# A change to a kernel

A Trainium2 kernel in raw Bass. Each change is traced through the code before it is run; then its result is given, and at the end why.

## The inputs

From the reference program:

~~~python
D_MODEL = 1024
BATCH = 1
SEQ = 512
DEPTH = 1
DEC_BATCH = 8
DEC_SEQ = 4
PAST_LEN = 1024
PAGE_SIZE = 128
HEAD_DIM = 64
ATTN_WIDTH = D_MODEL // 2
N_HEADS = ATTN_WIDTH // HEAD_DIM
N_KV = 2
GROUP = N_HEADS // N_KV
KV_WIDTH = N_KV * HEAD_DIM
CONV_WIDTH = D_MODEL - ATTN_WIDTH
CONV_K = 31
CMP_LEN = 32
CMP_STRIDE = 16
CMP_HIDDEN = 256
SEL_BLOCK = 64
TOP_N = 16
WINDOW = 512
N_BUCKETS = 32
MAX_DISTANCE = 128
Q_BLOCK = 64
PEER_HEADS = 8
PEER_DQ = 256
N_KEYS = 128
N_EXPERTS = N_KEYS * N_KEYS
PEER_TOPK = 16
PEER_BLOCK = 256
FORCE_SCORE = 1.0e4
EPS = 1e-6
SPLIT_SIZES = (ATTN_WIDTH, KV_WIDTH, KV_WIDTH, KV_WIDTH, KV_WIDTH, KV_WIDTH, KV_WIDTH, 3 * N_HEADS, 2 * CONV_WIDTH)
IN_COLS = sum(SPLIT_SIZES)
kernel_name = 'hymba_nsa_conformer_peer_step'
~~~

The reference program's inputs, by name, type and shape:

~~~text
x_prompt: float32 [1, 512, 1024]
x_sample: float32 [8, 4, 1024]
c_prompt: float32 [1, 1024]
c_sample: float32 [8, 1024]
cache_cmp_kv: float32 [1, 80, 128, 2, 2, 64]
cache_sel_kv: float32 [1, 80, 128, 2, 2, 64]
cache_win_kv: float32 [1, 8, 512, 2, 2, 64]
state_conv: float32 [1, 8, 30, 512]
page_table: int32 [8, 8]
rel_bias: float32 [32, 8]
w_ada: float32 [1, 1024, 6144]
b_ada: float32 [1, 6144]
norm1: float32 [1, 1024]
w_in: float32 [1, 1024, 2328]
q_norm: float32 [1, 64]
k_norm: float32 [1, 3, 64]
cmp_pe: float32 [1, 2, 32, 64]
cmp_w1: float32 [1, 2, 2048, 256]
cmp_b1: float32 [1, 2, 256]
cmp_w2: float32 [1, 2, 256, 64]
cmp_b2: float32 [1, 2, 64]
conv_w: float32 [1, 31, 512]
conv_b: float32 [1, 512]
conv_ln_g: float32 [1, 512]
conv_ln_b: float32 [1, 512]
attn_out_norm: float32 [1, 512]
conv_out_scale: float32 [1, 512]
w_out: float32 [1, 1024, 1024]
norm2: float32 [1, 1024]
peer_q: float32 [1, 1024, 2048]
peer_keys: float32 [1, 8, 2, 128, 128]
expert_u: float32 [1, 16384, 1024]
expert_v: float32 [1, 16384, 1024]
~~~

## The kernel

This version passes the check below. Parts that the changes do not touch are left out, as marked.

~~~python
from contextlib import ExitStack
import numpy as np
import concourse.bass as bass
from concourse import mybir
ALU = mybir.AluOpType
ACT = mybir.ActivationFunctionType
AX = mybir.AxisListType.X
F32 = mybir.dt.float32
I32 = mybir.dt.int32
U32 = mybir.dt.uint32
P = 128
D = 1024
KD = D // P
# ... lines 14 to 25 left out
CW = D - AW
# ... lines 27 to 30 left out
TILES = 5
PT = SEQ // P
TOK = SEQ + NS
# ... lines 34 to 39 left out
PH = 8
NK = 128
TK = 16
NEG = -1.0e30
# ... lines 44 to 53 left out
def span(ap, axis, n):
    out = ap.unsqueeze(axis)
    shape = list(out.shape)
    shape[axis] = n
# ... lines 58 to 60 left out
        self.eng, self.sem, self.n = eng, sem, 0
# ... lines 62 to 65 left out
def shape_constants():
    part = np.arange(P)
    ident = np.eye(P, dtype=np.float32)
    b4, g, t = part // 32, part // 16 % 2, part % 4
    same = (b4[:, None] == b4) & (g[:, None] == g) & (t[:, None] == t)
    other = np.zeros((P, 2, NB), np.float32)
    for hi in range(2):
        other[:, hi] = np.where(np.arange(NB)[None] == (b4 + 4 * hi)[:, None], 0.0, NEG)
    iota = np.tile(np.arange(32, dtype=np.float32), (P, 1))
    pick = np.zeros((P, P + NS), np.float32)
# ... lines 76 to 78 left out
    consts = np.concatenate([ident, same.astype(np.float32), other.reshape(P, -1), iota, pick], axis=1)
    dist = DMAX - np.arange(OHW)
    n = np.maximum(dist, 0)
    nf = np.maximum(n, 1).astype(np.float32)
    large = 16 + (np.log(nf / np.float32(16)) / np.float32(np.log(8.0)) * 16).astype(np.int32)
    bucket = np.where(n < 16, n, np.minimum(large, BUCKETS - 1))
    onehot = np.zeros((BUCKETS + 2, OHW), np.float32)
    onehot[bucket[dist >= 0], np.nonzero(dist >= 0)[0]] = 1.0
# ... lines 87 to 91 left out
class Env:
    def __init__(self, nc, ctx, io):
        self.nc, self.ctx, self.sems = nc, ctx, []
# ... lines 95 to 116 left out
        self.conv_b = io["conv_b"]
        self.conv_ln_g = io["conv_ln_g"]
        self.conv_ln_b = io["conv_ln_b"]
        self.attn_out_norm = io["attn_out_norm"]
        self.conv_out_scale = io["conv_out_scale"]
        self.w_out = io["w_out"]
# ... lines 123 to 130 stand in the diff
        self.y_sample = io["y_sample"]
        self.new_cmp_prompt = io["new_cmp_prompt"]
        self.new_sel_prompt = io["new_sel_prompt"]
        self.new_win_prompt = io["new_win_prompt"]
        self.new_conv_prompt = io["new_conv_prompt"]
        self.new_cmp_sample = io["new_cmp_sample"]
# ... lines 137 to 139 left out
    def sem(self, name):
        handle = self.nc.alloc_semaphore(name=name)
        self.sems.append(handle)
        return handle
# ... lines 144 to 147 left out
    def sb(self, name, shape, dt=F32, ctx=None):
        return (ctx or self.ctx).enter_context(self.nc.sbuf_tensor(name, shape, dt))
def keep(e):
# ... lines 151 to 153 left out
    e.ident = e.consts[:, C_ID:C_ID + P]
# ... lines 155 to 158 left out
def stage_ada(e):
    nc = e.nc
    with ExitStack() as ctx:
        NW = 12
        craw = e.sb("craw", [9, D], ctx=ctx)
        cexp = e.sb("cexp", [9, D], ctx=ctx)
# ... lines 165 to 167 left out
        norms = e.sb("norms", [P, 2, D], ctx=ctx)
# ... lines 169 to 176 left out
        s_w = [e.sem(f"w_ada_loaded{i}") for i in range(3)]
# ... lines 178 to 194 left out
        with nc.Block() as block:
            @block.sync
            def _(sp):
# ... lines 198 to 200 left out
                sp.dma_start(norms[:, 0, :], e.norm1.to_broadcast([P, D])).then_inc(s_in, 16)
                sp.dma_start(norms[:, 1, :], e.norm2.to_broadcast([P, D])).then_inc(s_in, 16)
# ... lines 203 to 205 left out
                for n in range(NW):
                    if n >= 3:
                        sp.wait_ge(s_mm, n - 2)
                    sp.dma_start(w[:, n % 3], w_ada[:, :, n * 512:(n + 1) * 512]).then_inc(s_w[n % 3], 16)
                    if n >= 3:
                        sp.wait_ge(s_mod, n - 2)
                    sp.dma_start(bada[:, n % 3], e.b_ada[:, n * 512:(n + 1) * 512].to_broadcast([9, 512])
                                 ).then_inc(s_w[n % 3], 16)
            @block.gpsimd
            def _(pool):
                for h in range(H):
# ... lines 217 to 219 left out
                    src = bass.AP(e.skew.tensor, h * P * TW + P - 1, [[TW - 1, P], [1, 512]])
# ... lines 221 to 223 left out
            def _(act):
                act.wait_ge(s_in, 80)
                nc.scalar.activation(cexp[:], craw[:], ACT.Exp, scale=-1.0).then_inc(s_ce, 1)
            @block.tensor
            def _(pe):
                pe.wait_ge(s_c, 1)
                for k in range(KD):
                    last = nc.tensor.transpose(e.bank[0][:, k * 9:(k + 1) * 9], craw[:, k * P:(k + 1) * P],
                                               e.ident[0:9, 0:9])
# ... lines 233 to 243 left out
                for n in range(NW):
                    pe.wait_ge(s_w[n % 3], 32 * (n // 3 + 1))
# ... lines 246 to 274 left out
            def _(dve):
# ... lines 276 to 281 left out
                nc.vector.tensor_tensor(craw[:], craw[:], cexp[:], ALU.mult).then_inc(s_c, 1)
# ... lines 283 to 289 left out
                def keep_spread(n):
                    m, half = n // 2, n % 2
                    for s in range(2):
# ... lines 293 to 297 left out
                        if m in (1, 4):
                            ins = nc.vector.scalar_tensor_tensor(dst, src, 1.0,
                                                                 norms[0:r, m // 4, half * 512:(half + 1) * 512],
                                                                 ALU.add, ALU.mult)
# ... lines 302 to 304 left out
                for n in range(NW):
                    dve.wait_ge(s_mm, n + 1)
                    nc.vector.tensor_tensor(mod[:, n % 3], e.bank[n % 2][0:9, :],
                                            bada[:, n % 3], ALU.add).then_inc(s_mod, 1)
# ... lines 309 to 325 left out
                for hi in range(2):
                    nc.vector.tensor_tensor(e.bias_new[:, hi], span(e.bias_n4[:], 1, NB), span(other[:, hi], 2, DT),
                                            ALU.add).then_inc(s_bk, 1)
                dve.wait_ge(s_bk, NBIAS + 2)
def stage_project(e):
    nc = e.nc
    with ExitStack() as ctx:
        hT = e.sb("hT", [P, KD, TOK], ctx=ctx)
        xt = e.sb("x_tiles", [P, 2, D], ctx=ctx)
        ht = e.sb("h_tiles", [P, 2, D], ctx=ctx)
# ... lines 336 to 338 left out
        eb = e.sb("glu_exp", [P, 2, TOK], ctx=ctx)
# ... lines 340 to 344 left out
        s_w = [e.sem(f"w_in_loaded{i}") for i in range(2)]
# ... lines 346 to 368 left out
        with nc.Block() as block:
            @block.sync
            def _(sp):
                for i in range(2):
                    sp.dma_start(xt[0:rows(i), i], x_of[i]).then_inc(s_x[i], 16)
                for c in range(2):
                    sp.dma_start(w[:, c, :, 0:chunks[c][1]],
                                 w_in[:, :, chunks[c][0]:chunks[c][0] + chunks[c][1]]).then_inc(s_w[c], 16)
# ... lines 377 to 384 left out
                for c in range(2, 5):
                    if c - 2 < 3:
                        sp.wait_ge(s_z, 5 * (c - 1))
                    sp.dma_start(w[:, c % 2, :, 0:chunks[c][1]],
                                 w_in[:, :, chunks[c][0]:chunks[c][0] + chunks[c][1]]).then_inc(s_w[c % 2], 16)
# ... lines 390 to 407 left out
            def _(act):
                for i in range(TILES):
# ... lines 410 to 414 left out
                    nc.scalar.activation(ht[0:r, i % 2], xt[0:r, i % 2], ACT.Square,
                                         accum_out=ss[0:r, i:i + 1]).then_inc(s_sq, 1)
# ... lines 417 to 433 left out
                for ct in range(4):
# ... lines 435 to 437 left out
                    nc.scalar.activation(eb[:, ct % 2, 0:SEQ], e.bank[ct % 2][:], ACT.Exp, scale=-1.0)
                    nc.scalar.activation(eb[:, ct % 2, SEQ:], e.bank[2 + ct % 2][:, 0:NS], ACT.Exp,
                                         scale=-1.0).then_inc(s_ge, 1)
            @block.vector
            def _(dve):
                link = Chain(dve, s_hc)
                nc.vector.memset(e.convu[:, :, 0:CK - 1], 0.0)
                for i in range(TILES):
# ... lines 446 to 448 left out
                    nc.vector.tensor_scalar(rs[0:r, i:i + 1], ss[0:r, i:i + 1], 1.0 / D, EPS, ALU.mult,
                                            ALU.add).then_inc(s_var, 1)
                    dve.wait_ge(s_rs, i + 1)
                    link(nc.vector.reciprocal(rs[0:r, i:i + 1], rs[0:r, i:i + 1]))
                    link(nc.vector.scalar_tensor_tensor(ht[0:r, i % 2], xt[0:r, i % 2], rs[0:r, i:i + 1],
                                                        e.mods1[0:r, s, 1, :], ALU.mult, ALU.mult))
                    nc.vector.tensor_tensor(ht[0:r, i % 2], ht[0:r, i % 2], e.mods1[0:r, s, 0, :],
                                            ALU.add).then_inc(s_h, 1)
# ... lines 457 to 463 left out
                for ct in range(4):
                    dve.wait_ge(s_ge, ct + 1)
                    g = eb[:, ct % 2]
# ... lines 467 to 470 left out
                    nc.vector.tensor_tensor(e.convu[:, ct, CK - 1:SEQW], e.convu[:, ct, CK - 1:SEQW], g[:, 0:SEQ],
                                            ALU.mult)
                    v = conv_s[:, ct, :, CK - 1:]
                    nc.vector.tensor_tensor(v, v, g[:, SEQ:].rearrange("p (b t) -> p b t", b=NB),
                                            ALU.mult).then_inc(s_gu, 1)
# ... lines 476 to 482 left out
            def _(pe):
                for i in range(TILES):
# ... lines 485 to 488 left out
                    for k in range(KD):
                        last = nc.tensor.transpose(e.bank[2 * (i % 2) + k // 4][:, (k % 4) * r:(k % 4 + 1) * r],
                                                   ht[0:r, i % 2, k * P:(k + 1) * P], e.ident[0:r, 0:r])
                    last.then_inc(s_hT, 1)
                pe.wait_ge(s_cv, 64)
                for ct in range(4):
                    last = nc.tensor.transpose(e.bank[7][:, ct * 32:(ct + 1) * 32], cwr[:, ct * P:(ct + 1) * P],
                                               e.ident[0:CK + 1, 0:CK + 1])
                last.then_inc(s_cT, 1)
                pe.wait_ge(s_hk, TILES)
                for a in range(2):
                    for ct in range(4):
                        last = nc.tensor.transpose(e.bank[6 - 6 * a][:, ct * 120:(ct + 1) * 120],
                                                   hist[:, a, ct * P:(ct + 1) * P], e.ident[0:120, 0:120])
                    last.then_inc(s_cT, 1)
                for c in range(3):
                    pe.wait_ge(s_w[c % 2], 16 * (c // 2 + 1))
# ... lines 506 to 515 left out
                for c in range(2):
                    pe.wait_ge(s_w[(c + 3) % 2], 16 * ((c + 3) // 2 + 1))
# ... lines 518 to 535 left out
def stage_qk(e):
    nc = e.nc
    with ExitStack() as ctx:
# ... lines 539 to 550 left out
        s_ge = e.sem("gate_exp")
# ... lines 552 to 556 left out
        with nc.Block() as block:
# ... lines 558 to 596 left out
            def _(act):
                for i in range(TILES):
                    r = rows(i)
                    nc.scalar.activation(e.gates[0:r, i, :], e.z[0:r, i, NG * HD:ROWCOLS], ACT.Exp,
                                         scale=-1.0).then_inc(s_ge, 1)
# ... lines 602 to 633 left out
            def _(dve):
# ... lines 635 to 638 left out
                for i in range(TILES):
# ... lines 640 to 642 left out
                    nc.vector.tensor_scalar(gs[0:r, i, :], gs[0:r, i, :], 1.0 / HD, EPS, ALU.mult,
                                            ALU.add).then_inc(s_var, 1)
# ... lines 645 to 668 left out
            def _(pe):
                for i in range(TILES):
# ... lines 671 to 679 left out
                    nc.tensor.transpose(b1[:, r:2 * r], e.z[0:r, i, KW:KW + P], e.ident[0:r, 0:r]).then_inc(s_tr, 1)
def stage_compress(e):
# ... lines 682 to 687 left out
    with ExitStack() as ctx:
# ... lines 689 to 697 left out
        hb = e.sb("cmp_hidden_bias", [P, 2, 2], ctx=ctx)
# ... lines 699 to 705 left out
        s_w = [e.sem(f"cmp_weights_loaded_{c}") for c in "kv"]
# ... lines 707 to 728 left out
        with nc.Block() as block:
# ... lines 730 to 750 left out
            def _(act):
                act.dma_start(gain[:], e.k_norm[0, 0:1].to_broadcast([P, HD])).then_inc(s_w[0], 16)
                def load_weights(kv):
                    act.dma_start(per[0:16, kv, :], e.cmp_pe[0, kv].rearrange("(k s) d -> k (s d)", s=2)
                                  ).then_inc(s_w[kv], 16)
                    act.dma_start(per[16:18, kv, :], e.cmp_b1[0, kv:kv + 1].rearrange("o (a n) -> (o a) n", a=2)
                                  ).then_inc(s_w[kv], 16)
                    act.dma_start(w1[:], e.cmp_w1[0, kv].rearrange("(k p) n -> p k n", p=P)).then_inc(s_w[kv], 16)
                    act.dma_start(w2[:, kv], e.cmp_w2[0, kv].rearrange("(k p) n -> p k n", p=P)).then_inc(s_w[kv], 16)
                    act.dma_start(b2[:, kv], e.cmp_b2[0, kv:kv + 1].to_broadcast([P, HD])).then_inc(s_w[kv], 16)
                load_weights(0)
                for kv in range(2):
# ... lines 763 to 773 left out
                    for g in range(G):
                        for hh in range(2):
# ... lines 776 to 779 left out
                            nc.scalar.activation(hid[:, g, hh, NB * NC_S:], e.bank[5 + 2 * (j % 2)][:, 0:NC_P],
                                                 ACT.Gelu_apprx_tanh, bias=hb[:, kv, hh:hh + 1]).then_inc(s_hk, 1)
# ... lines 782 to 784 left out
            def _(pool):
                for slot in range(2):
                    pool.sem_inc(s_pk[slot], 1)
# ... lines 788 to 798 left out
            def _(dve):
                link = Chain(dve, s_ch)
                for kv in range(2):
# ... lines 802 to 810 left out
                    if kv == 1:
# ... lines 812 to 814 left out
                        nc.vector.tensor_scalar(csum[:], csum[:], 1.0 / HD, EPS, ALU.mult, ALU.add).then_inc(s_sq, 1)
                    dve.wait_ge(s_hb, kv + 1)
                    nc.vector.tensor_tensor(hb[:, kv], e.bank[6][:, 0:2], peT[:, kv, 16:18], ALU.add).then_inc(s_hbk, 1)
                    if kv == 0:
# ... lines 819 to 824 left out
                        nc.vector.tensor_tensor(crow[0:NC_P, 16:18, :],
                                                e.bank[2][0:NC_P, 0:P].rearrange("p (g d) -> p g d", d=HD),
                                                span(b2[0:NC_P, 0, :], 1, G), ALU.add).then_inc(s_ok, 1)
# ... lines 828 to 830 left out
                nc.vector.tensor_tensor(crow[:], crow[:], span(gain[0:NC_S, :], 1, NR), ALU.mult).then_inc(s_n, 1)
# ... lines 832 to 844 left out
            def _(pe):
                for kv in range(2):
# ... lines 847 to 860 left out
                    pe.wait_ge(s_w[kv], 96 if kv == 0 else 80)
                    nc.tensor.transpose(e.bank[7][:, 0:18], per[:, kv, :], e.ident[0:18, 0:18]).then_inc(s_pe, 1)
# ... lines 863 to 908 left out
def stage_prompt(e):
# ... lines 910 to 914 left out
    with ExitStack() as ctx:
# ... lines 916 to 935 left out
        with nc.Block(no_gpsimd_drain=True) as block:
            @block.gpsimd
            def _(pool):
                ct = 3
                src = e.convu[:, ct]
                nc.gpsimd.tensor_scalar(e.convo[:, ct], src[:, 0:CONVO], e.cw[:, ct, 0:1], e.cw[:, ct, CK:CK + 1],
                                        ALU.mult, ALU.add).then_inc(s_cv, 1)
                for k in range(1, CK):
# ... lines 944 to 948 left out
                    nc.gpsimd.tensor_tensor(e.convo[:, ct], e.convo[:, ct], tap[:, k % 2], ALU.add).then_inc(s_cv, 1)
            @block.scalar
            def _(act):
                for u, (qt, h, br) in enumerate(units):
# ... lines 953 to 956 left out
                    nc.scalar.activation(L[:, u % 3, 0:n], L[:, u % 3, 0:n], ACT.Exp, bias=nm[:, u % 3:u % 3 + 1],
                                         accum_out=den[:, qt % 2, br, h:h + 1]).then_inc(s_e, 1)
            @block.vector
            def _(dve):
# ... lines 961 to 984 left out
                def combine(qt):
# ... lines 986 to 997 left out
                    nc.vector.tensor_tensor(e.attn[:, qt], part[:, 0], part[:, 2], ALU.add).then_inc(s_c, 1)
                for u, (qt, h, br) in enumerate(units):
# ... lines 1000 to 1008 left out
                    nc.vector.tensor_tensor_reduce(out=L[:, u % 3, 0:n], in0=e.bank[u % 2][:, 0:n], in1=bias,
                                                   scale=1.0, scalar=NEG, op0=ALU.add, op1=ALU.max,
                                                   accum_out=m[:, u % 3:u % 3 + 1]).then_inc(s_l, 1)
                    dve.wait_ge(s_l, u + 1)
                    nc.vector.tensor_scalar(nm[:, u % 3:u % 3 + 1], m[:, u % 3:u % 3 + 1], NEG / 10, -1.0,
                                            ALU.max, ALU.mult).then_inc(s_m, 1)
# ... lines 1015 to 1062 left out
def stage_sample(e):
    nc = e.nc
    with ExitStack() as ctx:
# ... lines 1066 to 1103 left out
        with nc.Block(no_gpsimd_drain=True) as block:
# ... lines 1105 to 1117 left out
            def _(act):
                for hi in range(2):
# ... lines 1120 to 1133 left out
                    for q, l in enumerate((pc[:, 1:1 + NC_S], lsel, lwin)):
                        act.wait_ge(s_nm, 3 * hi + q + 1)
                        nc.scalar.activation(l, l, ACT.Exp, bias=st[:, 4 + q:5 + q],
                                             accum_out=st[:, d + q:d + q + 1]).then_inc(s_ex, 1)
            @block.vector
            def _(dve):
                link = Chain(dve, s_ch)
                iota = e.consts[:, C_IOTA:C_IOTA + NSEL]
                for hi in range(2):
# ... lines 1143 to 1154 left out
                    for c in range(2):
                        nc.vector.tensor_tensor(lsel[:, c * 512:(c + 1) * 512], SB[c][:],
                                                e.bias_s[:, c * 512:(c + 1) * 512], ALU.add)
                    link(nc.vector.tensor_tensor(lsel[:, PAST:], NBK[:, 0:NS],
                                                 e.bias_new[:, hi].rearrange("p b t -> p (b t)"), ALU.add))
# ... lines 1160 to 1162 left out
                    link(nc.vector.tensor_reduce(blk[:], pc[:, 0:4 * NSEL].rearrange("p (j c) -> p j c", c=4), AX,
                                                 ALU.add))
                    nc.vector.tensor_tensor(blk[:], blk[:], pc[:, 4:4 * NSEL + 1:4], ALU.add).then_inc(s_bs, 1)
# ... lines 1166 to 1169 left out
                    link(nc.vector.scalar_tensor_tensor(kk, imp, st[:, 13:14], iota[:, 1:NSEL - 2],
                                                        ALU.is_equal, ALU.mult))
                    link(nc.vector.tensor_reduce(st[:, 14:15], kk, AX, ALU.max))
                    link(nc.vector.tensor_scalar(dmask[:, 1:NSEL - 2], kk, st[:, 14:15], NEG, ALU.is_equal, ALU.mult))
                    old = lsel[:, 0:PAST].rearrange("p (j c) -> p j c", c=64)
                    link(nc.vector.tensor_tensor(old, old, span(dmask[:, 0:NSEL - 1], 2, 64), ALU.add))
# ... lines 1176 to 1178 left out
                    for q, l in ((1, lsel), (2, lwin)):
                        dve.wait_ge(s_ex, 3 * hi + q + 1)
                        link(nc.vector.reciprocal(st[:, 12 + q:13 + q], st[:, 8 + q:9 + q]))
                        link(nc.vector.tensor_tensor(st[:, 12 + q:13 + q], st[:, 12 + q:13 + q],
                                                     e.gates_s[:, hi, q:q + 1], ALU.mult))
# ... lines 1184 to 1211 left out
            def _(pe):
                pe.sem_inc(s_o, 1)
                for hi in range(2):
                    if hi:
                        pe.wait_ge(s_p, 3)
                    for b4 in range(4):
# ... lines 1218 to 1220 left out
                        for q in range(3):
# ... lines 1222 to 1226 left out
                            for i in range(4):
                                src = selr[:, b4, 4 * q + i, 0:P] if q < 2 else winr[:, b4, i, 0:P]
                                last = nc.tensor.transpose(e.bank[5 + j % 2][:, i * P:(i + 1) * P], src, e.ident)
# ... lines 1230 to 1243 left out
                    for a, src in enumerate(srcs):
# ... lines 1245 to 1248 left out
                        ins = nc.tensor.transpose(e.bank[5 + q % 2][0:n, a % 4 * P:(a % 4 + 1) * P], src, e.ident)
# ... lines 1250 to 1268 left out
                for h in range(H):
                    lo = h // R * HD
                    last = nc.tensor.transpose(e.bank[5 + h // R][0:NS, h % R * HD:(h % R + 1) * HD],
                                               oS[lo:lo + HD, h].rearrange("p a b t -> p (a b t)"),
                                               e.ident[lo:lo + HD, lo:lo + HD])
                last.then_inc(s_or, 1)
def stage_mix(e):
    nc = e.nc
    with ExitStack() as ctx:
        w = e.sb("w_out_sb", [P, KD, D], ctx=ctx)
        catT = e.sb("mix_transposed", [P, 2, KD, P], ctx=ctx)
        xt = e.sb("x_again", [P, 2, D], ctx=ctx)
# ... lines 1281 to 1285 left out
        s_w = e.sem("w_out_loaded")
# ... lines 1287 to 1308 left out
        with nc.Block(no_gpsimd_drain=True) as block:
            @block.sync
            def _(sp):
                for a, g in enumerate((e.attn_out_norm, e.conv_ln_g, e.conv_ln_b, e.conv_out_scale)):
                    sp.dma_start(gains[:, a], g.to_broadcast([P, CW])).then_inc(s_g, 16)
                sp.dma_start(w[:], e.w_out[0].rearrange("(k p) n -> p k n", p=P)).then_inc(s_w, 16)
# ... lines 1315 to 1318 left out
            def square(act, i):
                r = rows(i)
                act.wait_ge(s_x1, i + 1)
                nc.scalar.activation(e.tap[0:r].rearrange("p a n -> p (a n)")[:, 0:D], e.x1[0:r, i], ACT.Square,
                                     accum_out=st[0:r, i, 4:5]).then_inc(s_h2, 1)
# ... lines 1324 to 1326 left out
            def _(act):
                for i in range(TILES):
                    r = rows(i)
                    act.wait_ge(s_ct, i + 1)
                    nc.scalar.activation(conv[0:r, i], e.bank[i % 2][0:r, :], ACT.Copy,
                                         accum_out=st[0:r, i, 0:1]).then_inc(s_cy, 1)
                    act.wait_ge(s_yc, i + 1)
                    nc.scalar.activation(tmp[0:r, 0], conv[0:r, i], ACT.Square, accum_out=st[0:r, i, 2:3])
                    nc.scalar.activation(tmp[0:r, 1], e.attn[0:r, i], ACT.Square,
                                         accum_out=st[0:r, i, 3:4]).then_inc(s_sq, 1)
# ... lines 1337 to 1355 left out
            def _(dve):
# ... lines 1357 to 1361 left out
                for i in range(TILES):
# ... lines 1363 to 1367 left out
                    nc.vector.tensor_scalar(st[0:r, i, 2:4], st[0:r, i, 2:4], 1.0 / CW, EPS, ALU.mult,
                                            ALU.add).then_inc(s_vr, 1)
                    dve.wait_ge(s_rt, i + 1)
                    link(nc.vector.reciprocal(st[0:r, i, 2:4], st[0:r, i, 2:4]))
                    link(nc.vector.scalar_tensor_tensor(conv[0:r, i], conv[0:r, i], st[0:r, i, 2:3], gains[0:r, 1],
                                                        ALU.mult, ALU.mult))
                    nc.vector.scalar_tensor_tensor(e.attn[0:r, i], e.attn[0:r, i], st[0:r, i, 3:4], gains[0:r, 0],
                                                   ALU.mult, ALU.mult)
                    nc.vector.tensor_tensor(conv[0:r, i], conv[0:r, i], gains[0:r, 2], ALU.add).then_inc(s_cn, 1)
                for i in range(TILES):
                    r = rows(i)
                    dve.wait_ge(s_si, i + 1)
                    nc.vector.tensor_tensor(conv[0:r, i], conv[0:r, i], gains[0:r, 3], ALU.mult).then_inc(s_ca, 1)
                for i in range(TILES):
                    r, s = rows(i), int(i == PT)
                    dve.wait_ge(s_mm, i + 1)
                    for q in range(2):
                        c = slice(q * 512, (q + 1) * 512)
                        last = nc.vector.tensor_tensor(e.x1[0:r, i, c], e.bank[4 + 2 * (i % 2) + q][0:r, :],
                                                       e.mods[0:r, s, 0, c], ALU.mult)
                    link(last)
                    dve.wait_ge(s_x[i % 2], 16 * (i // 2 + 1))
                    nc.vector.tensor_tensor(e.x1[0:r, i], e.x1[0:r, i], xt[0:r, i % 2], ALU.add).then_inc(s_x1, 1)
                    dve.wait_ge(s_h2, i + 1)
                    nc.vector.tensor_scalar(st[0:r, i, 4:5], st[0:r, i, 4:5], 1.0 / D, EPS, ALU.mult,
                                            ALU.add).then_inc(s_v2, 1)
                    dve.wait_ge(s_r2, i + 1)
                    link(nc.vector.reciprocal(st[0:r, i, 4:5], st[0:r, i, 4:5]))
                    link(nc.vector.scalar_tensor_tensor(e.h2[0:r, i], e.x1[0:r, i], st[0:r, i, 4:5],
                                                        e.mods[0:r, s, 2], ALU.mult, ALU.mult))
                    nc.vector.tensor_tensor(e.h2[0:r, i], e.h2[0:r, i], e.mods[0:r, s, 1], ALU.add).then_inc(s_hd, 1)
            @block.tensor
            def _(pe):
                pe.wait_ge(s_cs, 1)
                for i in range(TILES):
# ... lines 1403 to 1405 left out
                    for ct in range(4):
                        src = e.convo[:, ct, i * P:(i + 1) * P] if i < PT else csm[:, ct]
                        last = nc.tensor.transpose(e.bank[i % 2][0:r, ct * P:(ct + 1) * P], src, e.ident)
                    last.then_inc(s_ct, 1)
                pe.wait_ge(s_cy, TILES)
                pe.wait_ge(s_w, 16)
# ... lines 1412 to 1421 left out
                for i in range(TILES):
# ... lines 1423 to 1426 left out
                    for k in range(KD):
                        src = e.attn[0:r, i, k * P:(k + 1) * P] if k < 4 else conv[0:r, i, (k - 4) * P:(k - 3) * P]
                        last = nc.tensor.transpose(e.bank[2 * (i % 2) + k // 4][:, k % 4 * r:(k % 4 + 1) * r], src,
                                                   e.ident[0:r, 0:r])
# ... lines 1431 to 1434 left out
def window(convo):
    ap = convo[:]
    pstep = ap.ap[0][0]
    return bass.AP(ap.tensor, ap.offset + SEQW, [[pstep, P], [CONVO, 4], [SMPW, NB], [1, DT]])
def stage_route(e):
    nc = e.nc
    HC = 2 * PH
    QW = 256
    NQ = HC * P // QW
    with ExitStack() as ctx:
# ... lines 1445 to 1461 left out
        with nc.Block(no_gpsimd_drain=True) as block:
# ... lines 1463 to 1504 left out
            def _(pe):
                for j in range(HC):
# ... lines 1507 to 1509 left out
                    nc.tensor.transpose(e.bank[4 + j // 4 % 2][:, j % 4 * P:(j % 4 + 1) * P], kr[:, j % 4],
                                        e.ident).then_inc(s_kt, 1)
                for i in range(TILES):
# ... lines 1513 to 1515 left out
                    for k in range(KD):
                        last = nc.tensor.transpose(e.bank[2 * (i % 2) + k // 4][:, k % 4 * r:(k % 4 + 1) * r],
                                                   e.h2[0:r, i, k * P:(k + 1) * P], e.ident[0:r, 0:r])
# ... lines 1519 to 1533 left out
                for i in range(TILES):
                    r = rows(i)
                    for q in range(4):
                        if i >= 1:
                            pe.wait_ge(s_sk[q % 2], 2 * (i - 1) + q // 2 + 1)
                        for a in range(4):
                            j = 4 * q + a
                            last = nc.tensor.matmul(e.bank[4 + q][0:r, a * P:(a + 1) * P], qT[:, j, i * P:i * P + r],
                                                    keysT[:, j], start=True, stop=True)
# ... lines 1543 to 1556 stand in the diff
        ix = e.sb("half_index", [P, HC, TK], U32, ctx=ctx)
        ixf = e.sb("half_index_f", [P, HC, TK], ctx=ctx)
        cand = e.sb("sums", [P, PH, TK, TK], ctx=ctx)
        tv = e.sb("top_sums", [P, PH, TK], ctx=ctx)
        tp = e.sb("top_places", [P, PH, TK], U32, ctx=ctx)
        ab = e.sb("places_split", [P, 2, PH, TK], U32, ctx=ctx)
        abf = e.sb("places_split_f", [P, 2, PH, TK], ctx=ctx)
        sel = e.sb("picked_index", [P, 2, PH, TK], ctx=ctx)
# ... lines 1565 to 1574 stand in the diff
        s_v = e.sem("buffers_free")
        s_acc = e.sem("tile_summed")
        s_ch = e.sem("experts_chain")
        s_sx = e.sem("gate_shifted")
        s_ex = e.sem("route_gate_exp")
        s_rt = e.sem("tile_routed")
# ... lines 1581 to 1609 stand in the diff
                    r = rows(i)
                    sp.wait_ge(s_y, i + 1)
                    sp.dma_start(out_of[i], yt[0:r, i % 2]).then_inc(s_yo[i % 2], 16)
                for j in range(2):
                    sp.wait_ge(s_yo[j], 16 * ((TILES + 1 - j) // 2))
            @block.scalar
            def _(act):
# ... lines 1617 to 1640 stand in the diff
                iota = e.consts[:, C_IOTA:C_IOTA + TK]
                def top16(n, src, vals, idx):
                    for j in range(n):
                        last = nc.vector.max(vals(j)[:, 0:8], src(j))
                    link(last)
                    for j in range(n):
                        nc.vector.max_index(idx(j)[:, 0:8], vals(j)[:, 0:8], src(j))
# ... lines 1648 to 1656 left out
                def route(i, part):
# ... lines 1658 to 1661 left out
                    if part in (4, 5):
                        vv = v[0:r].rearrange("p (h c) k -> p h c k", c=2)
                        o = 4 * (part - 4)
                        link(nc.vector.tensor_tensor(cand[0:r, o:o + 4], span(vv[:, o:o + 4, 0], 3, TK),
                                                     span(vv[:, o:o + 4, 1], 2, TK), ALU.add))
                        flat = cand[0:r].rearrange("p h a b -> p h (a b)")
                        top16(4, lambda j: flat[:, o + j], lambda j: tv[0:r, o + j], lambda j: tp[0:r, o + j])
                    gs = e.gsm[0:r, i].rearrange("p (h k) -> p h k", h=PH)
                    if part == 5:
                        nc.vector.tensor_tensor(gs, tv[0:r], span(tv[0:r, :, 0], 2, TK), ALU.subtract).then_inc(s_sx, 1)
                    if part == 6:
# ... lines 1673 to 1678 left out
                        for c in range(2):
                            wide = span(span(iota[0:r], 1, TK), 1, PH)
                            link(nc.vector.tensor_tensor(hot[0:r], span(abf[0:r, c], 3, TK), wide, ALU.is_equal))
                            link(nc.vector.tensor_tensor(hot[0:r], hot[0:r], span(ii[:, :, c], 2, TK), ALU.mult))
                            link(nc.vector.tensor_reduce(sel[0:r, c], hot[0:r], AX, ALU.add))
                        link(nc.vector.scalar_tensor_tensor(sel[0:r, 0], sel[0:r, 0], float(NK), sel[0:r, 1],
                                                            ALU.mult, ALU.add))
                        nc.vector.tensor_copy(e.eidx[0:r, i].rearrange("p (h k) -> p h k", h=PH),
                                              sel[0:r, 0]).then_inc(s_rt, 1)
                        dve.wait_ge(s_ex, i + 1)
                        link(nc.vector.tensor_reduce(sm[0:r], gs, AX, ALU.add))
                        link(nc.vector.reciprocal(sm[0:r], sm[0:r]))
                        link(nc.vector.tensor_tensor(gs, gs, span(sm[0:r], 2, TK), ALU.mult))
                nc.vector.memset(zero[:], 0.0).then_inc(s_z, 1)
                for part in range(7):
                    route(0, part)
# ... lines 1695 to 1709 stand in the diff
                    if i >= 2:
                        dve.wait_ge(s_yo[i % 2], 16 * (i // 2))
                    for c in range(2):
                        cs = slice(c * 512, (c + 1) * 512)
                        last = nc.vector.tensor_tensor(yt[0:r, i % 2, cs], e.bank[2 * (i % 2) + c][0:r, :],
                                                       e.gate2[0:r, s, cs], ALU.mult)
                    link(last)
                    nc.vector.tensor_tensor(yt[0:r, i % 2], yt[0:r, i % 2], e.x1[0:r, i], ALU.add).then_inc(s_y, 1)
            @block.tensor
            def _(pe):
                pe.wait_ge(s_z, 1)
                for i in range(TILES):
                    r = rows(i)
                    if i >= 2:
                        pe.wait_ge(s_y, i - 1)
# ... lines 1725 to 1743 stand in the diff
def build(nc, io):
    with ExitStack() as ctx:
        e = Env(nc, ctx, io)
        keep(e)
        e.gate2 = e.sb("gate2", [P, 2, D])
        region = e.sb("rows_region", [P, 2 * TILES * D])
# ... lines 1750 to 1752 left out
        e.x1 = region[:, 0:TILES * D].rearrange("p (i d) -> p i d", i=TILES)
        e.h2 = region[:, TILES * D:].rearrange("p (i d) -> p i d", i=TILES)
        with ExitStack() as late:
            e.mods = e.sb("mods", [P, 2, 3, D], ctx=late)
# ... lines 1757 to 1764 left out
            with ExitStack() as early:
                e.mods1 = e.sb("mods1", [P, 2, 2, D], ctx=early)
# ... lines 1767 to 1790 left out
        e.eidx = e.sb("expert_index", [P, TILES, PH * TK], I32)
        e.gsm = e.sb("expert_gate", [P, TILES, PH * TK])
        e.scores = e.sb("key_scores", [P, TILES, 2 * PH, NK])
        stage_route(e)
        stage_experts(e)
OUTS = [
    ("y_prompt", (1, SEQ, D)), ("y_sample", (NB, DT, D)),
    ("new_cmp_prompt", (1, 1, SEQ, 2, G, HD)), ("new_sel_prompt", (1, 1, SEQ, 2, G, HD)),
    ("new_win_prompt", (1, 1, WIN, 2, G, HD)), ("new_conv_prompt", (1, 1, CK - 1, CW)),
    ("new_cmp_sample", (1, NB, DT, 2, G, HD)), ("new_sel_sample", (1, NB, DT, 2, G, HD)),
    ("new_win_sample", (1, NB, WIN, 2, G, HD)), ("new_conv_sample", (1, NB, CK - 1, CW)),
]
def kernel(**inputs):
# ... lines 1804 to 1809 stand in the diff
        a = np.ascontiguousarray(a)
        arrays[f"in_{name}"] = a
        io[name] = nc.dram_tensor(f"in_{name}", a.shape, mybir.dt.from_np(a.dtype), kind="ExternalInput").ap()
    for name, shape in OUTS:
        io[name] = nc.dram_tensor(f"out_{name}", shape, F32, kind="ExternalOutput").ap()
    build(nc, io)
    r = run_bass_kernel_spmd(nc, [arrays], core_ids=[0])
    return tuple(r.results[0][f"out_{name}"] for name, _ in OUTS)
~~~

## The check

Each version is built for the chip and then run in the instruction-level simulator with its race detector on. The run must end, and the outputs must be finite and agree with the reference within bounds. A version can fail by a data race, a semaphore race, a deadlock, NaN or inf, wrong values, a read of memory that it has not written, or a refusal by the build. The simulator fills memory that was never written with NaN and refuses most reads of bytes that still belong to an earlier tile.

## Change 1, to the kernel above

~~~diff
--- before.py
+++ after.py
@@ -123,8 +123,7 @@
         self.norm2 = io["norm2"]
         self.peer_q = io["peer_q"]
         self.peer_keys = io["peer_keys"]
-        self.expert_u = io["expert_u"]
-        self.expert_v = io["expert_v"]
+        self.expert_uv = io["expert_uv"]
         self.consts_in = io["consts_in"]
         self.onehot_in = io["onehot_in"]
         self.y_prompt = io["y_prompt"]
@@ -1543,14 +1542,15 @@
                         last.then_inc(s_s, 1)
 def stage_experts(e):
     nc = e.nc
-    RING = TK
+    RING = 10
+    GR = 4
+    GROUPS = PH * TK // GR
     HC = 2 * PH
     with ExitStack() as ctx:
-        ring = e.sb("expert_rows", [P, RING, D], ctx=ctx)
-        eb = e.sb("head_experts", [P, 2, TK], I32, ctx=ctx)
-        dots = e.sb("head_dots", [P, 2, TK], ctx=ctx)
-        act_v = e.sb("head_gelu", [P, 2, TK], ctx=ctx)
-        wv = e.sb("head_weights", [P, 2, TK], ctx=ctx)
+        ring = e.sb("expert_rows", [P, RING, 2 * D], ctx=ctx)
+        dots = e.sb("group_dots", [P, 2, GR], ctx=ctx)
+        act_v = e.sb("group_gelu", [P, 2, GR], ctx=ctx)
+        wv = e.sb("group_weights", [P, 2, GR], ctx=ctx)
         diag = e.sb("weight_diagonals", [P, 4, P], ctx=ctx)
         zero = e.sb("zero_block", [P, P], ctx=ctx)
         v = e.sb("half_top", [P, HC, TK], ctx=ctx)
@@ -1565,10 +1565,8 @@
         sm = e.sb("gate_sums", [P, PH], ctx=ctx)
         yt = e.sb("y_tiles", [P, 2, D], ctx=ctx)
         s_buf = [e.sem(f"rows_landed{j}") for j in range(RING)]
-        s_ix = e.sem("head_experts_ready")
         s_z = e.sem("zero_ready")
         s_u = e.sem("dots_done")
-        s_go = e.sem("gathers_let_go")
         s_ga = e.sem("gelu_done")
         s_w = e.sem("weights_ready")
         s_d = e.sem("diagonals_ready")
@@ -1581,29 +1579,19 @@
         s_y = e.sem("y_ready")
         s_yo = [e.sem(f"y_stored{j}") for j in range(2)]
         out_of = [e.y_prompt[0, i * P:(i + 1) * P, :] for i in range(PT)] + [e.y_sample.rearrange("b t d -> (b t) d")]
-        eu, ev = e.expert_u[0], e.expert_v[0]
+        uv = e.expert_uv
         with nc.Block() as block:
             @block.gpsimd
             def _(pool):
                 for i in range(TILES):
                     r = rows(i)
                     pool.wait_ge(s_rt, i + 1)
-                    with pool.Fori(0, PH // 2) as hb:
-                        for p in range(2):
-                            q = 2 * hb + (PH * i + p)
-                            nc.gpsimd.tensor_copy(eb[0:r, p], e.eidx[0:r, i, bass.ds(hb * (2 * TK) + p * TK, TK)]
-                                                  ).then_inc(s_ix, 1)
-                            pool.wait_ge(s_ix, q + 1)
-                            for j in range(TK):
-                                pool.wait_ge(s_v, q * TK + (j + 1))
-                                pool.sem_inc(s_go, 1)
-                                pool.indirect_dma_start(ring[0:r, j], None, eu, bass.IndirectOffsetOnAxis(
-                                    ap=eb[0:r, p, j:j + 1], axis=0)).then_inc(s_buf[j], 16)
-                            for j in range(TK):
-                                pool.wait_ge(s_u, q * TK + (j + 1))
-                                pool.sem_inc(s_go, 1)
-                                pool.indirect_dma_start(ring[0:r, j], None, ev, bass.IndirectOffsetOnAxis(
-                                    ap=eb[0:r, p, j:j + 1], axis=0)).then_inc(s_buf[j], 16)
+                    for j in range(PH * TK):
+                        n = PH * TK * i + j
+                        if n >= RING:
+                            pool.wait_ge(s_v, n - RING + 1)
+                        pool.indirect_dma_start(ring[0:r, n % RING], None, uv, bass.IndirectOffsetOnAxis(
+                            ap=e.eidx[0:r, i, j:j + 1], axis=0)).then_inc(s_buf[n % RING], 16)
             @block.sync
             def _(sp):
                 for i in range(TILES):
@@ -1617,24 +1605,24 @@
                 def gate_exp(i):
                     act.wait_ge(s_sx, i + 1)
                     nc.scalar.activation(e.gsm[0:rows(i), i], e.gsm[0:rows(i), i], ACT.Exp).then_inc(s_ex, 1)
-                def head(q, p, r):
-                    act.wait_ge(s_u, q * TK + TK)
+                def group(q, r):
+                    p = q % 2
+                    act.wait_ge(s_u, GR * (q + 1))
                     nc.scalar.activation(act_v[0:r, p], dots[0:r, p], ACT.Gelu_apprx_tanh).then_inc(s_ga, 1)
                     act.wait_ge(s_w, q + 1)
-                    for j in range(TK):
-                        act.wait_ge(s_v, q * TK + (RING + j - 3))
-                        nc.scalar.activation(diag[:, j % 4], e.ident, ACT.Copy,
+                    for j in range(GR):
+                        n = GR * q + j
+                        if n >= 4:
+                            act.wait_ge(s_v, n - 3)
+                        nc.scalar.activation(diag[:, n % 4], e.ident, ACT.Copy,
                                              scale=wv[:, p, j:j + 1]).then_inc(s_d, 1)
                 gate_exp(0)
                 for i in range(TILES):
                     r = rows(i)
-                    with act.Fori(0, PH // 2 - 1) as hb:
-                        for p in range(2):
-                            head(2 * hb + (PH * i + p), p, r)
-                    if i + 1 < TILES:
-                        gate_exp(i + 1)
-                    for p in range(2):
-                        head(PH * (i + 1) - 2 + p, p, r)
+                    for q in range(GROUPS):
+                        if q == GROUPS - 2 * (TK // GR) and i + 1 < TILES:
+                            gate_exp(i + 1)
+                        group(GROUPS * i + q, r)
             @block.vector
             def _(dve):
                 link = Chain(dve, s_ch)
@@ -1695,15 +1683,22 @@
                 for i in range(TILES):
                     r, s = rows(i), int(i == PT)
                     for h in range(PH):
-                        q, p = PH * i + h, h % 2
-                        for j in range(TK):
-                            dve.wait_ge(s_buf[j], q * 32 + 16)
-                            nc.vector.tensor_tensor_reduce(
-                                out=ring[0:r, j], in0=ring[0:r, j], in1=e.h2[0:r, i], scale=1.0, scalar=0.0,
-                                op0=ALU.mult, op1=ALU.add, accum_out=dots[0:r, p, j:j + 1]).then_inc(s_u, 1)
-                        dve.wait_ge(s_ga, q + 1)
-                        nc.vector.tensor_tensor(wv[0:r, p], act_v[0:r, p], e.gsm[0:r, i, h * TK:(h + 1) * TK],
-                                                ALU.mult).then_inc(s_w, 1)
+                        for g in range(TK // GR):
+                            q = (PH * i + h) * (TK // GR) + g
+                            p = q % 2
+                            for j in range(GR):
+                                n = GR * q + j
+                                row = ring[0:r, n % RING, 0:D]
+                                dve.wait_ge(s_buf[n % RING], 16 * (n // RING + 1))
+                                nc.vector.tensor_tensor_reduce(
+                                    out=row, in0=row, in1=e.h2[0:r, i], scale=1.0, scalar=0.0,
+                                    op0=ALU.mult, op1=ALU.add, accum_out=dots[0:r, p, j:j + 1]).then_inc(s_u, 1)
+                            dve.wait_ge(s_ga, q + 1)
+                            if q >= 2:
+                                dve.wait_ge(s_d, GR * (q - 1))
+                            o = h * TK + g * GR
+                            nc.vector.tensor_tensor(wv[0:r, p], act_v[0:r, p], e.gsm[0:r, i, o:o + GR],
+                                                    ALU.mult).then_inc(s_w, 1)
                         if i + 1 < TILES and h < 7:
                             route(i + 1, h)
                     dve.wait_ge(s_acc, i + 1)
@@ -1725,19 +1720,15 @@
                     acc = [e.bank[2 * (i % 2) + c][:] for c in range(2)]
                     for c in range(2):
                         last = nc.tensor.matmul(acc[c], zero[:], e.h2[:, 0, 0:512], start=True, stop=False)
-                    if i == 0:
-                        last.then_inc(s_v, RING)
-                    with pe.Fori(0, PH // 2) as hb:
-                        for p in range(2):
-                            q = 2 * hb + (PH * i + p)
-                            for j in range(TK):
-                                pe.wait_ge(s_d, q * TK + (j + 1))
-                                pe.wait_ge(s_buf[j], q * 32 + 32)
-                                for c in range(2):
-                                    last = nc.tensor.matmul(acc[c], diag[:, j % 4],
-                                                            ring[:, j, c * 512:(c + 1) * 512],
-                                                            start=False, stop=False)
-                                last.then_inc(s_v, 1)
+                    for j in range(PH * TK):
+                        n = PH * TK * i + j
+                        pe.wait_ge(s_d, n + 1)
+                        pe.wait_ge(s_buf[n % RING], 16 * (n // RING + 1))
+                        for c in range(2):
+                            last = nc.tensor.matmul(acc[c], diag[:, n % 4],
+                                                    ring[:, n % RING, D + c * 512:D + (c + 1) * 512],
+                                                    start=False, stop=False)
+                        last.then_inc(s_v, 1)
                     for c in range(2):
                         last = nc.tensor.matmul(acc[c], zero[:], e.h2[:, 0, 0:512], start=False, stop=True)
                     last.then_inc(s_acc, 1)
@@ -1804,6 +1795,8 @@
     import concourse.bacc as bacc
     from concourse.bass_utils import run_bass_kernel_spmd
     consts, onehot = shape_constants()
+    inputs = dict(inputs)
+    inputs["expert_uv"] = np.concatenate([inputs.pop("expert_u")[0], inputs.pop("expert_v")[0]], axis=1)
     nc = bacc.Bacc("TRN2", target_bir_lowering=False, num_devices=1)
     arrays, io = {}, {}
     for name, a in {**inputs, "consts_in": consts, "onehot_in": onehot}.items():
~~~

### Trace

1. The hunks in order.
- Env: `expert_u` and `expert_v` give way to one `expert_uv`.
- Allocation: `RING` 16→10, `GR = 4`, `GROUPS = 32`; `ring` rows grow to 2·D; `eb` goes; `dots`, `act_v`, `wv` become [P,2,4].
- Semaphores: `s_ix` and `s_go` go; `s_buf` has 10 members.
- Pool: the Fori loop becomes 128 straight gathers per tile, indexed from `e.eidx`.
- Act: `head` becomes `group`; `gate_exp` is placed at q == 24.
- Vector: dots and weights per group of 4, with a new wait on `s_d`.
- PE: the seed `then_inc(s_v, RING)` goes; matmuls read columns D..2D of the slot.
- `kernel`: the two tables are concatenated on the host.

2. Host table. `inputs.pop("expert_u")[0]` and `expert_v` likewise drop the leading axis, as `e.expert_u[0]` did. Concatenation on axis 1 gives [16384, 2048], U in columns 0..1023 and V in 1024..2047. The loop over `{**inputs, ...}` declares `in_expert_uv` and sets `io["expert_uv"]`, which Env reads. The dictionary copy precedes the pops. The halves match the readers: DVE `0:D`, PE `D + c*512`.

3. Space. Does the larger ring fit? Bytes per partition: gate2 8192, region 40960, eidx 2560, gsm 2560, scores 40960, ring 10·8192 = 81920, three group buffers 96, diag 2048, zero 512, v/ix/ixf 3072, cand 8192, tv/tp 1024, ab/abf/sel 3072, sm 32, yt 8192. With the constants at 464 columns, 1856, this makes 205248. The Trainium skill, in its SBUF page, gives about 208 KiB usable. That leaves about 7.5 KiB. The diff's line numbers (`v` at 1556, `sm` at 1565) show no other allocation between them, so `hot` is not an extra buffer in that list. Some lines of `keep` are left out, so the total is not fully closed; the printed part fits.

4. Gathers. For n = 0..9 there is only `pool.wait_ge(s_rt, 1)`. At n = 10, slot 0, the wait is s_v ≥ 1, matmul 0 done. At n = 300, slot 0, s_v ≥ 291, matmul 290 done. At n = 639, slot 9, s_v ≥ 630, matmul 629 done. The removed seed of RING is matched by `n - RING + 1` and the `n >= RING` guard. The index is now read straight from `e.eidx`; its writer, `tensor_copy(e.eidx[0:r, i]...).then_inc(s_rt, 1)`, is covered by `s_rt >= i+1`. The removed `s_ix` wait guarded only the copy into `eb`.

5. Slot counts. Row n waits `16 * (n // RING + 1)`: n = 0 gives 16, n = 10 gives 32, n = 639 gives 1024. Can two transfers fill one count together? The skill's DMA page warns that two DMAs sharing a semaphore can satisfy a wait early. Here gather n+10 starts only after matmul n, which itself waited for the full count of gather n, so one is in flight per slot.

6. Overwriting U while DVE still uses it. DVE writes its product over `row`. The next gather waits only on PE. The path is: the dot raises `s_u`; ACT waits `GR * (q + 1)`, then raises `s_ga`; DVE waits that and raises `s_w`; ACT waits that and raises `s_d`; PE waits `s_d >= n+1` and raises `s_v`. Every dot of the group precedes its matmuls. DVE columns 0..1023 and PE columns 1024..2047 of one slot do not overlap.

7. Double buffers with p = q % 2. For `dots`, group q writes after `s_ga >= q-1` was seen in group q-2, so the Gelu had read them. For `act_v`, ACT's Gelu for q follows its wait on `s_w >= q-1` in group q-2. For `wv`, the write in q must follow the diagonals of q-2: `s_d >= 4(q-1)` covers diagonals 0..4q-5, ending with that group. At q = 2 this is 4, at q = 159 it is 632. Each closes exactly.

8. `diag[:, n % 4]`: n = 4 waits s_v ≥ 1, matmul 0 done; n = 639 waits 636, matmul 635 done. PE reads diagonal n after s_d ≥ n+1. Increments come in order from one engine.

9. Deadlock. Group q's last gather, row 4q+3, needs s_v ≥ 4q-6, thus matmul 4q-7, in group q-2. For q = 2 that is row 11 needing matmul 1. Matmuls of group q-2 need only its own rows and diagonals. ACT's diagonals of q-1 need matmuls through 4q-5, again no row of group q. DVE's `s_ga` wait in q needs ACT to finish q-1, which depends on the `s_w` already issued. DVE's `s_d >= 4(q-1)` needs group q-2, ahead of ACT's Gelu for q. No cycle.

10. Tile boundaries. ACT enters `gate_exp(i + 1)` before group 24 and needs `s_sx` from part 5, routed after h = 5, groups 20..23, whose Gelus ACT has issued. Part 6, after h = 6, waits `s_ex`, which ACT raised before group 24. `s_rt` from part 6 lets pool start the next tile; DVE's remaining groups 28..31 need only gathers already issued. PE at i = 2 waits s_y ≥ 1, which follows DVE's `s_acc` wait. It all moves forward.

11. Last tile, r = 32. PE reads `ring[:, ...]` over 128 partitions and ACT reads `wv[:, p, j:j+1]` over 128. Partitions 32..127 hold finite values from tiles 0..3, since all 10 slots and both halves were written at r = 128. The diagonal's off-diagonal zeros keep them out of rows 0..31, and only `[0:r]` of the banks is read. No uninitialised byte is met.

12. Operands. The accumulator group keeps its opening `start=True` zero matmul on banks 0–1 or 2–3, so the PSUM page's first-matmul rule is met. The weight slice `o = h*16 + g*4` reaches 124..127 at the end, inside 128. Gather destination [r, 2048] is one contiguous 8 KiB run, and indirect transfers issue from GpSimd as the skill asks.

13. Weighing. The riskiest new access is the gather into a slot gated only by `s_v`; `pool.wait_ge(s_v, n - RING + 1)`, with the chain of step 6, closes it. The remaining doubt is the partly unseen space total, with about 7.5 KiB to spare. The forecast is a pass.

Verdict before the run: it passes the check (chance of passing: 86 in 100).

### Result

The version passed the check. It also gave the right result on a Trainium2 chip.

## Why change 1 passed

A near version deadlocked:

~~~text
DeadlockException: Deadlock detected!
simulate(): machine quiescent with 9 timeline(s) still parked — deadlock:
  Core 0: ACT waits for DVE, DVE waits for ACT.
  The program has branches, so an instruction said to be still to come may never run.
  Core 0: ACT is stuck at I-10518 (Activation, kernel.py:1611): dots_done (Sem188) is 112 and must be >= 116. DVE I-17678 (ISA, kernel.py:1693) would add 1, but comes 5 instructions after I-12634, where DVE is stuck; 527 more instructions would add to it.
[cut]
~~~

From that version to this one:

~~~diff
--- before.py
+++ after.py
@@ -1621,5 +1621,5 @@
                     r = rows(i)
                     for q in range(GROUPS):
-                        if q == GROUPS - 2 and i + 1 < TILES:
+                        if q == GROUPS - 2 * (TK // GR) and i + 1 < TILES:
                             gate_exp(i + 1)
                         group(GROUPS * i + q, r)
~~~

The delicate place is where ACT runs `gate_exp(i + 1)` among its groups. DVE routes the next tile after each head of four groups. `route(i + 1, 5)` raises `s_sx` after groups 20..23, and `route(i + 1, 6)` waits `s_ex` after groups 24..27. ACT executes in program order, so its exponential must come after group 23 and before group 28. The line `if q == GROUPS - 2 * (TK // GR) and i + 1 < TILES:` puts it before group 24, since 32 - 8 = 24.

The near version used `GROUPS - 2`, which is 30. Its message has ACT waiting for `dots_done` ≥ 116, which is `GR * (q + 1)` at q = 28, with 112 done: groups 0..27 complete. DVE was stuck five instructions before the next dot, likely at the `dve.wait_ge(s_ex, i + 1)` of part 6; the message does not name that wait. ACT would raise `s_ex` only before group 30, so each waited for the other.

The deciding rule comes from the code: in-order waits between two queues must not form a cycle. The skill's PSUM page states that ScalarE and VectorE queues are strict FIFO. A placement before groups 25..28 would also satisfy both waits by count (not run). The chip result is reported separately as right.

The trace in hindsight. Step 10 decided it: `s_ex`, needed after h = 6, is raised before group 24, and `s_sx` comes from part 5 after groups 20..23. One clause there is false: "DVE's remaining groups 28..31 need only gathers already issued". After group 27 in tile 0 at most 112 matmuls are done, so `pool.wait_ge(s_v, n - RING + 1)` permits gathers through row 121; rows 122..127 still wait on `s_v`. Those need later matmuls, not `s_rt`, so the conclusion stands. Step 13 called the ring gather riskiest, whereas the near run failed at the gate placement. The build settles step 3's doubt over the partly unseen space total.

To carry over. When a loop is cut into finer groups, convert every position at which one engine serves another's interleaved stage, and check that it falls after the signal it waits for and before the other engine's wait.
